# A change to a kernel

A Trainium2 kernel in raw Bass. Each change is traced through the code before it is run; then its result is given, and at the end why.

## The inputs

From the reference program:

~~~python
D_MODEL = 1024
BATCH = 1
SEQ = 256
DEPTH = 1
RET_HEADS = 4
RET_QK_DIM = 64
RET_V_DIM = 128
RET_CHUNK = 128
RET_WIDTH = RET_HEADS * RET_V_DIM
MOBA_HEADS = 8
MOBA_HEAD_DIM = 64
MOBA_WIDTH = MOBA_HEADS * MOBA_HEAD_DIM
MOBA_BLOCK = 256
MOBA_TOPK = 3
MOBA_QBLOCK = 64
REL_BUCKETS = 32
REL_MAX_DIST = 128
D_FF = -(-8 * D_MODEL // (3 * 256)) * 256
MIX_WIDTH = RET_WIDTH + MOBA_WIDTH
IN_COLS = 2 * RET_HEADS * RET_QK_DIM + 2 * RET_WIDTH + 3 * MOBA_WIDTH
EPS = 1e-6
ROPE_BASE = 10000.0
kernel_name = "hybrid_retention_moba_sandwich_block"
_drawn_inputs = setup_inputs
def setup_inputs(seed: int = 0) -> dict:
    key = jax.random.key(seed)
    ks = jax.random.split(key, 12)
    f32 = jnp.float32
    def w(k, shape, fan_in):
        return jax.random.normal(k, shape, f32) * fan_in ** -0.5
    def gain(k):
        return 1.0 + 0.02 * jax.random.normal(k, (DEPTH, D_MODEL), f32)
    return {
        "x": jax.random.normal(ks[0], (BATCH, SEQ, D_MODEL), f32),
        "w_in": w(ks[1], (DEPTH, D_MODEL, IN_COLS), D_MODEL),
        "w_out": w(ks[2], (DEPTH, MIX_WIDTH, D_MODEL), MIX_WIDTH),
        "pre_mix_norm": gain(ks[3]),
        "post_mix_norm": gain(ks[4]),
        "pre_ffn_norm": gain(ks[5]),
        "post_ffn_norm": gain(ks[6]),
        "rel_bias": 0.5 * jax.random.normal(ks[7], (REL_BUCKETS, MOBA_HEADS), f32),
        "w_gate": w(ks[8], (DEPTH, D_MODEL, D_FF), D_MODEL),
        "w_up": w(ks[9], (DEPTH, D_MODEL, D_FF), D_MODEL),
        "w_down": w(ks[10], (DEPTH, D_FF, D_MODEL), D_FF),
    }
def setup_inputs(seed=0):
    import zlib
    import numpy as np
    out = dict(_drawn_inputs(seed))
    spreads = {}
    factors = {'post_mix_norm': 3.484, 'pre_ffn_norm': 3.235, 'post_ffn_norm': 4.753}
    for name, (base, spread) in spreads.items():
        noise = np.random.default_rng([zlib.crc32(name.encode()), seed]).standard_normal(out[name].shape)
        drawn = base * np.exp(spread * noise) if base else spread * noise
        out[name] = __import__('jax').numpy.asarray(drawn.astype(out[name].dtype))
    for name, factor in factors.items():
        out[name] = (out[name] * factor).astype(out[name].dtype)
    return out
~~~

## The kernel

This version passes the check below. Parts that the changes do not touch are left out, as marked.

~~~python
import math
from contextlib import ExitStack
import numpy as np
import concourse.bass as bass
from concourse import mybir
F32 = mybir.dt.float32
F32R = mybir.dt.float32r
ALU = mybir.AluOpType
ACT = mybir.ActivationFunctionType
AX_X = mybir.AxisListType.X
P = 128
D = 1024
S = 256
NT = S // P
NK = D // P
RH, RD, RV = 4, 64, 128
MH, MD = 8, 64
MB = MH * MD // P
IN_COLS = 2 * RH * RD + 2 * RH * RV + 3 * MH * MD
DFF = -(-8 * D // (3 * 256)) * 256
EPS = 1e-6
BUCKETS, MAX_DIST = 32, 128
CW = 512
UNIT = 1024
RQK_COL, RV_COL, RG_COL, MQ_COL, MK_COL, MV_COL = range(6)
ORDER = [MQ_COL, MK_COL, MV_COL, RQK_COL, RV_COL, RG_COL]
NG = IN_COLS // CW
UPG = NK * CW // UNIT
KPU = UNIT // CW
N_IN = NG * UPG
WOUT_K = [4, 5, 6, 7, 0, 1, 2, 3]
N_OUT = len(WOUT_K)
FG = 256
NF = DFF // FG
GU = NK * 2 * FG // UNIT
DN = FG * D // (P * UNIT)
PER = GU + DN
RAW = 6
RING = 8
DRING = 4
HALVED = 3
LEAD = 5
LO_UNITS = {16: [], 17: [21], 18: [22], 19: [23, 24]}
MASKED = 1e30
REV = 2 * P + S // 2
Q_T, K_T, S0, RQK_T = 6, 9, 10, 18
PT_LAG, PV_LAG = 2, 3
RS_SLOT = {19: [0], 20: [1, 2], 21: [3]}
RS_BANK = [0, 0, 1, 0]
RPV_SLOT = {21: [0, 1], 22: [2, 3]}
MIX_T = 22
def backwards(ap):
    *outer, (step, n) = [list(d) for d in ap.ap]
    return bass.AP(ap.tensor, ap.offset + (n - 1) * step, [*outer, [-step, n]])
def hybrid_layer(nc, xt, x, g_in, g_post_mix, g_pre_ffn, g_post_ffn, rel_bias,
                 w_in, w_out, w_gu, w_dn, ident_c, rope_c, decay_c, bucket_c, bias_row, out):
    with ExitStack() as ctx:
        def sb(name, shape, dt=F32, scope=ctx):
            return scope.enter_context(nc.sbuf_tensor(name, shape, dt))
        def sem(name):
            return ctx.enter_context(nc.semaphore(name))
        raw = sb("raw", [P, RAW, UNIT])
        w_hi = sb("w_hi", [P, RING, UNIT], F32R)
        w_lo = sb("w_lo", [P, RING, UNIT], F32R)
        a_hi = sb("a_hi", [P, NK, S], F32R)
        a_lo = sb("a_lo", [P, NK, S], F32R)
        m_hi = sb("m_hi", [P, NK, S], F32R)
        m_lo = sb("m_lo", [P, NK, S], F32R)
        xs = sb("xs", [P, NT, D])
        xg = sb("xg", [P, NT, D])
        gm = sb("gm", [P, D])
        gp = sb("gp", [P, D])
        gf = sb("gf", [P, D])
        junk = sb("junk", [P, CW])
        ident = sb("ident", [P, P])
        gin = sb("gin", [P, NK])
        ms = sb("ms", [P, 4, NT, 2])
        va = sb("va", [P, 4, NT])
        rstd = sb("rstd", [P, 4, NT])
        nq = sb("nq", [P, NT])
        half = sb("half", [P, RH])
        warm = sb("warm", [P, RH])
        X_, MIX_, X1_, F_ = range(4)
        RET_ = 4
        FACTORS = [(what, t) for what in (X_, RET_, MIX_, X1_, F_) for t in range(NT)]
        with ExitStack() as attn:
            v = sb("v", [P, NT, CW], scope=attn)
            rv = sb("rv", [P, NT, CW], scope=attn)
            decay = sb("decay", [P, RH, 3 * P], scope=attn)
            rope = sb("rope", [P, NT, 3, RD // 2], scope=attn)
            lmin = sb("lmin", [P, NT, MH], scope=attn)
            esum = sb("esum", [P, NT, MH], scope=attn)
            erec = sb("erec", [P, NT, MH], scope=attn)
            rms4 = sb("rms4", [P, NT, RH], scope=attn)
            rs4 = sb("rs4", [P, NT, RH], scope=attn)
            with ExitStack() as early:
                xT = sb("xT", [P, NK, S], scope=early)
                qn = sb("qn", [P, NT, CW], scope=early)
                kn = sb("kn", [P, NT, CW], scope=early)
                rel = sb("rel", [BUCKETS + 1, MH], scope=early)
                bucket = sb("bucket", [BUCKETS + 1, REV], scope=early)
                brow = sb("brow", [MH, REV], scope=early)
            with ExitStack() as late:
                rot = sb("rot", [P, NT, CW], scope=late)
                rot_b = sb("rot_b", [P, CW], scope=late)
                rT = sb("rT", [P, 4, S], scope=late)
                rs = sb("rs", [P, RH, 3 * P], scope=late)
                with ExitStack() as mid:
                    bias = sb("bias", [P, MH, S], scope=mid)
                    qT = sb("qT", [P, MB, S], scope=mid)
                    kT = sb("kT", [P, MB, S], scope=mid)
                    pr = sb("pr", [P, 3, 3 * P], scope=mid)
# ... lines 113 to 125 left out
        bank01 = ctx.enter_context(nc.psum_tensor("bank01", [P, 2, CW], F32))
        bank23 = ctx.enter_context(nc.psum_tensor("bank23", [P, 2, CW], F32))
        bank45 = ctx.enter_context(nc.psum_tensor("bank45", [P, 2, CW], F32))
        bank67 = ctx.enter_context(nc.psum_tensor("bank67", [P, 2, CW], F32))
        pj = [bank01, bank23]
# ... lines 131 to 137 left out
        pf = [bank67, bank23]
        raw_half = [sem(f"raw_half{i}") for i in range(HALVED)]
        raw_loaded = [sem(f"raw_loaded{i}") for i in range(RAW)]
        warmed = sem("warmed")
        hi_half = sem("hi_half")
        lo_half = sem("lo_half")
        hi_ready = sem("hi_ready")
        lo_ready = sem("lo_ready")
        w_used = sem("w_used")
        d_used = sem("d_used")
        xt_loaded = [sem(f"xt_loaded{i}") for i in range(NK // KPU)]
        xt_first = sem("xt_first")
        gin_loaded = sem("gin_loaded")
        x_loaded = [sem(f"x_loaded{t}") for t in range(NT)]
        gm_loaded = sem("gm_loaded")
        gp_loaded = sem("gp_loaded")
        gf_loaded = sem("gf_loaded")
        ident_loaded = sem("ident_loaded")
        rope_loaded = sem("rope_loaded")
        decay_loaded = sem("decay_loaded")
        rel_loaded = sem("rel_loaded")
        rel_one = sem("rel_one")
        brow_done = sem("brow_done")
        brow_ready = sem("brow_ready")
        brow_stored = sem("brow_stored")
        bias_loaded = sem("bias_loaded")
        x_hi = sem("x_hi")
        x_lo = sem("x_lo")
        sq_done = sem("sq_done")
# ... lines 167 to 173 left out
        k_nat = sem("k_nat")
# ... lines 175 to 214 left out
        dn_done = sem("dn_done")
        f_done = sem("f_done")
        res_part = sem("res_part")
        res_ready = sem("res_ready")
        out_stored = sem("out_stored")
        def gu_n(g, s):
            return N_IN + N_OUT + GU + PER * (g - 1) + s
        def dn_n(g, j):
            if isinstance(g, int) and g == NF - 1:
                return N_IN + N_OUT + GU + PER * g + j
            return N_IN + N_OUT + GU + PER * g + GU + j
        assert PER == RAW
        def wait_raw(eng, n, rounds=0):
            eng.wait_ge(raw_loaded[n % RAW], 16 * rounds + 16 * (n // RAW + 1))
        def wait_factor(eng, what, t):
            eng.wait_ge(rstd_ready, FACTORS.index((what, t)) + 1)
        def wait_projection(eng, group, t):
            if t == 0:
                eng.wait_ge(proj_done, group + 1)
            else:
                eng.wait_ge(w_used, UPG * (group + 1))
        def wait_mixer(eng, t, c):
            if (t, c) == (1, 1):
                eng.wait_ge(w_used, N_IN + N_OUT)
            else:
                eng.wait_ge(wm_done, 2 * t + c + 1)
        def wait_gate_up(eng, g, t):
            if t == 0:
                eng.wait_ge(gu_done, g + 1)
            else:
                eng.wait_ge(w_used, GU * g + (N_IN + N_OUT + GU))
        def wait_down(eng, g, t):
            if t == 0:
                eng.wait_ge(dn_done, g + 1)
            else:
                eng.wait_ge(d_used, DN * g + DN)
        block = ctx.enter_context(nc.Block())
        @block.sync
        def _(sp):
            def load(n, slot, src):
                if not (isinstance(n, int) and n < RAW):
                    sp.wait_ge(lo_ready, n - RAW + 1)
                sp.dma_start(raw[:, slot, :], src).then_inc(raw_loaded[slot], 16)
            for n in range(N_IN):
                if n == 0:
                    sp.dma_start(xT[:, 0:1, :], xt[:, 0:1, :]).then_inc(xt_first, 16)
                elif n < NK // KPU:
                    sp.dma_start(xT[:, KPU * n:KPU * (n + 1), :], xt[:, KPU * n:KPU * (n + 1), :]
                                 ).then_inc(xt_loaded[n], 16)
                if 4 <= n < 4 + NT:
                    sp.dma_start(xs[:, n - 4, :], x[(n - 4) * P:(n - 3) * P, :]).then_inc(x_loaded[n - 4], 16)
                if n == 6:
                    sp.dma_start(ident[:, :], ident_c).then_inc(ident_loaded, 16)
                if n < HALVED:
                    for i in range(KPU):
                        sp.dma_start(raw[:, n, i * CW:(i + 1) * CW], w_in[n][:, i * CW:(i + 1) * CW]
                                     ).then_inc(raw_half[n] if i == 0 else raw_loaded[n], 16)
                        if (n, i) == (0, 0):
                            sp.dma_start(xT[:, 1:KPU, :], xt[:, 1:KPU, :]).then_inc(xt_loaded[0], 16)
                else:
                    load(n, n % RAW, w_in[n])
                if n == 10:
                    sp.dma_start(rope[:, :, :, :], rope_c).then_inc(rope_loaded, 16)
                if n == 12:
                    sp.dma_start(decay[:, :, :], decay_c).then_inc(decay_loaded, 16)
                if n == 14:
                    sp.dma_start(gp[:, :], g_pre_ffn.broadcast_to([P, D])).then_inc(gp_loaded, 16)
                if n == 16:
                    sp.dma_start(gm[:, :], g_post_mix.broadcast_to([P, D])).then_inc(gm_loaded, 16)
                if n == 18:
                    sp.dma_start(gf[:, :], g_post_ffn.broadcast_to([P, D])).then_inc(gf_loaded, 16)
            for i in range(N_OUT):
                load(N_IN + i, (N_IN + i) % RAW, w_out[i])
            base = N_IN + N_OUT
            for s in range(GU):
                load(base + s, (base + s) % RAW, w_gu[s])
            def group(g, n0):
                for s in range(GU):
                    load(gu_n(g, s), (n0 + s) % RAW, w_gu[GU * g + s])
                for j in range(DN):
                    load(dn_n(g - 1, j), (n0 + GU + j) % RAW, w_dn[DN * (g - 1) + j])
# ... lines 296 to 302 left out
            for t in range(NT):
                for c in range(2):
                    sp.wait_ge(res_ready, 2 * t + c + 1)
                    sp.dma_start(out[t * P:(t + 1) * P, c * CW:(c + 1) * CW],
                                 res[:, t, c * CW:(c + 1) * CW]).then_inc(out_stored, 16)
            sp.wait_ge(out_stored, 16 * 2 * NT)
        @block.gpsimd
        def _(pool):
            def factor(i):
                what, t = FACTORS[i]
                src = rms4[:, t, :] if what == RET_ else va[:, what, t:t + 1]
                dst = rs4[:, t, :] if what == RET_ else rstd[:, what, t:t + 1]
                pool.wait_ge(var_ready, i + 1)
                pool.tensor_tensor(dst, src, half[:, 0:src.shape[1]], ALU.pow).then_inc(rstd_ready, 1)
# ... lines 317 to 319 left out
            pool.wait_ge(half_ready, 1)
            pool.dma_start(rel[0:BUCKETS, :], rel_bias).then_inc(rel_loaded, 16)
            pool.dma_start(bucket[:, :], bucket_c).then_inc(rel_loaded, 16)
            for i in range(NT):
# ... lines 324 to 331 left out
            for t in range(NT):
                pool.wait_ge(x_loaded[t], 16)
                pool.tensor_tensor(xg[:, t, :], xs[:, t, :], gp[:, :], ALU.mult).then_inc(xg_ready, 1)
            pool.wait_ge(xg_ready, NT)
            pool.tensor_tensor(gp[:, :], gm[:, :], gp[:, :], ALU.mult).then_inc(xg_ready, 1)
            for what in (RET_, MIX_):
                for t in range(NT):
# ... lines 339 to 349 left out
        def _(act):
            def hi_in(n):
                wait_raw(act, n)
                if n >= RING:
                    act.wait_ge(w_used, n - RING + 1)
                act.activation(w_hi[:, n % RING, :], raw[:, n % RAW, :], ACT.Copy).then_inc(hi_ready, 1)
            squared = [0]
            def squares(what, t, c, src):
                if squared[0]:
                    act.wait_ge(sq_done, squared[0])
                squared[0] += 1
                act.activation(junk[:, 0:CW], src, ACT.Square, scale=1.0 / math.sqrt(D),
                               accum_out=ms[:, what, t, c:c + 1]).then_inc(sq_done, 1)
            act.dma_start(gin[:, :], g_in).then_inc(gin_loaded, 16)
            act.wait_ge(half_ready, 1)
            act.activation(warm[:, :], half[:, :], ACT.Copy).then_inc(warmed, 1)
            act.wait_ge(gin_loaded, 16)
            act.wait_ge(xt_first, 16)
            for i in range(NK // KPU):
                for k in range(KPU * i, KPU * (i + 1)):
                    if k == 1 or (k > 1 and k % KPU == 0):
                        act.wait_ge(xt_loaded[i], 16)
                    act.activation(a_hi[:, k, :], xT[:, k, :], ACT.Copy, scale=gin[:, k:k + 1]
                                   ).then_inc(x_hi, 1)
                    if i < HALVED:
                        cols = slice(k % KPU * CW, (k % KPU + 1) * CW)
                        if k % KPU == 0:
                            act.wait_ge(raw_half[i], 16)
                        else:
                            wait_raw(act, i)
                        act.activation(w_hi[:, i, cols], raw[:, i, cols], ACT.Copy
                                       ).then_inc(hi_half if k % KPU == 0 else hi_ready, 1)
                if i >= HALVED:
                    hi_in(i)
            hi_in(4)
            for t in range(NT):
                act.wait_ge(x_loaded[t], 16)
                for c in range(2):
                    squares(X_, t, c, xs[:, t, c * CW:(c + 1) * CW])
            act.wait_ge(brow_done, 1)
            act.activation(brow[:, :], wk[0:MH, 0, 0:REV], ACT.Copy).then_inc(brow_ready, 1)
            def rows_out(dst, group, scale, done):
                for t in range(NT):
                    wait_projection(act, group, t)
                    act.activation(dst[:, t, :], pj[group % 2][:, t, :], ACT.Copy,
                                   scale=scale(t)).then_inc(done, 1)
            def turned_out(dst, src, turned, done, order=lambda ap: ap):
                for t in range(NT):
                    act.wait_ge(turned, t + 1)
                    act.activation(dst[:, :, t * P:(t + 1) * P],
                                   order(src[:, t, :].rearrange("p (b i) -> p b i", i=P)), ACT.Copy
                                   ).then_inc(done, 1)
            def r_x(t):
                return rstd[:, X_, t:t + 1]
# ... lines 404 to 438 left out
            for t in range(NT):
                wait_projection(act, NG - 1, t)
                act.activation(gate[:, t, :], pj[1][:, t, :], ACT.Silu, scale=r_x(t)).then_inc(gate_ready, 1)
            for n in range(N_IN + LEAD, N_IN + N_OUT):
                hi_in(n)
# ... lines 444 to 450 left out
            def mixer_squares(t, c):
                wait_mixer(act, t, c)
                squares(MIX_, t, c, pm[t][:, c, :])
            def a_hi_part(t, c):
                act.wait_ge(hg_turned, 2 * t + c + 1)
                act.activation(a_hi[:, 4 * c:4 * c + 4, t * P:(t + 1) * P],
                               ph[:, c, :].rearrange("p (b i) -> p b i", i=P), ACT.Copy
                               ).then_inc(ahi_ready, 1)
            def x1_squares(t):
                for c in range(2):
                    act.wait_ge(x1_ready, 2 * t + c + 1)
                    squares(X1_, t, c, xs[:, t, c * CW:(c + 1) * CW])
# ... lines 463 to 468 left out
            def hi_gu(g, s, g0):
                n0 = gu_n(g0, s)
                wait_raw(act, n0, g - g0)
                a0 = N_IN + N_OUT + GU * g0 + s
                act.wait_ge(w_used, N_IN + N_OUT + GU * g + s - RING + 1)
                act.activation(w_hi[:, a0 % RING, :], raw[:, n0 % RAW, :], ACT.Copy).then_inc(hi_ready, 1)
            def hi_dn(g, j, g0):
                n0 = dn_n(g0, j)
                wait_raw(act, n0, g - g0)
                if not (isinstance(g, int) and DN * g + j < DRING):
                    act.wait_ge(d_used, DN * g + j - DRING + 1)
                act.activation(d_hi[:, (DN * g0 + j) % DRING, :], raw[:, n0 % RAW, :], ACT.Copy
                               ).then_inc(hi_ready, 1)
            def silu(g, t):
                wait_gate_up(act, g, t)
                if not (isinstance(g, int) and g == 0):
                    act.wait_ge(hid_ready[t], g)
                act.activation(sil[:, t, :], pg[:, t, 0:FG], ACT.Silu, scale=rstd[:, X1_, t:t + 1]
                               ).then_inc(sil_ready[t], 1)
            def h_hi_part(g, t):
                act.wait_ge(h_turned[t], g + 1)
                if not (isinstance(g, int) and g == 0):
                    wait_down(act, g - 1, t)
                act.activation(h_hi[:, t, :, :], pt[:, t, 0:FG].rearrange("p (b i) -> p b i", i=P),
                               ACT.Copy).then_inc(hhi_ready[t], 1)
            def group(g, g0, more=True):
                if more:
                    for s in range(GU - 1):
                        hi_gu(g + 1, s, g0 + 1)
                silu(g, 0)
                h_hi_part(g - 1, 1)
                if more:
                    hi_gu(g + 1, GU - 1, g0 + 1)
                for j in range(DN):
                    hi_dn(g, j, g0)
                silu(g, 1)
                h_hi_part(g, 0)
# ... lines 506 to 510 left out
            hi_gu(1, 2, 1)
            wait_factor(act, X1_, 0)
            silu(0, 0)
            hi_gu(1, 3, 1)
            x1_squares(1)
            hi_dn(0, 0, 0)
            wait_factor(act, X1_, 1)
            silu(0, 1)
            h_hi_part(0, 0)
# ... lines 520 to 531 left out
        def _(dve):
            steps = [0]
            def small(ins):
                steps[0] += 1
                ins.then_inc(stat, 1)
                dve.wait_ge(stat, steps[0])
            def lo_in(n):
                dve.wait_ge(hi_ready, n + 1)
                dve.tensor_tensor(w_lo[:, n % RING, :], raw[:, n % RAW, :],
                                  w_hi[:, n % RING, :].bitcast(F32), ALU.subtract).then_inc(lo_ready, 1)
            def factor(what, t, squared):
                dve.wait_ge(sq_done, squared)
                dve.tensor_scalar(va[:, what, t:t + 1], ms[:, what, t, 0:1], ms[:, what, t, 1:2], EPS,
                                  ALU.add, ALU.add).then_inc(var_ready, 1)
            dve.wait_ge(gin_loaded, 16)
            dve.wait_ge(xt_first, 16)
            for i in range(NK // KPU):
                for k in range(KPU * i, KPU * (i + 1)):
                    if k == 1 or (k > 1 and k % KPU == 0):
                        dve.wait_ge(xt_loaded[i], 16)
                    dve.wait_ge(x_hi, k + 1)
                    dve.scalar_tensor_tensor(out=a_lo[:, k, :], in0=xT[:, k, :], scalar=gin[:, k:k + 1],
                                             in1=a_hi[:, k, :].bitcast(F32), op0=ALU.mult,
                                             op1=ALU.subtract).then_inc(x_lo, 1)
                    if i < HALVED:
                        cols = slice(k % KPU * CW, (k % KPU + 1) * CW)
                        dve.wait_ge(hi_half if k % KPU == 0 else hi_ready, i + 1)
                        dve.tensor_tensor(w_lo[:, i, cols], raw[:, i, cols], w_hi[:, i, cols].bitcast(F32),
                                          ALU.subtract).then_inc(lo_half if k % KPU == 0 else lo_ready, 1)
                if i >= HALVED:
                    lo_in(i)
            lo_in(4)
            for t in range(NT):
                factor(X_, t, 2 * t + 2)
            wait_factor(dve, X_, NT - 1)
            dve.tensor_scalar(nq[:, :], rstd[:, X_, :], -1.0 / math.sqrt(MD), None, ALU.mult
                              ).then_inc(nq_ready, 1)
            def rotary(t):
                half = RD // 2
                r = rstd[:, X_, t:t + 1]
                src = pj[1][:, t, :].rearrange("p (n d) -> p n d", d=half)
                halves = pj[1][:, t, :].rearrange("p (n a d) -> p n a d", a=2, d=half)
                turned = rot_b[:, :].rearrange("p (n a d) -> p n a d", a=2, d=half)
                def table(i, n):
                    return rope[:, t, i:i + 1, :].broadcast_to([P, n, half])
# ... lines 577 to 585 left out
            def logits(h):
                dve.wait_ge(s_done, h + 1)
                if h >= 3:
                    dve.wait_ge(pt_done, h - 2)
                for t, (a, b) in enumerate([(0, P), (P, 3 * P)]):
                    ins = dve.tensor_tensor_reduce(out=pr[:, h % 3, a:b], in0=wk[:, 0, a:b],
                                                   in1=bias[:, h, P - t * P:S], scale=1.0,
                                                   scalar=3.0e38, op0=ALU.add, op1=ALU.min,
                                                   accum_out=lmin[:, t, h:h + 1])
                ins.then_inc(l_ready, 1)
            for u in range(N_IN):
                if 0 <= u - (S0 + 1) < MH:
# ... lines 598 to 620 left out
                if u == S0 + PV_LAG + MH:
# ... lines 622 to 624 left out
                    for t in range(NT):
                        dve.tensor_tensor(mix[:, t, CW:D].rearrange("p (h e) -> p h e", e=MD),
                                          po[:, t, :].rearrange("p (h e) -> p h e", e=MD),
                                          erec[:, t, :].unsqueeze(2).broadcast_to([P, MH, MD]),
                                          ALU.mult).then_inc(mix_ready, 1)
                if u > S0 + PT_LAG + MH:
                    lo_in(u + LEAD)
                if u == MIX_T + 1:
# ... lines 633 to 645 left out
                    for t in range(NT):
                        wait_factor(dve, RET_, t)
                        dve.tensor_tensor(ret[:, t, :].rearrange("p (h e) -> p h e", e=RV),
                                          ro[:, t, :].rearrange("p (h e) -> p h e", e=RV),
                                          rs4[:, t, :].unsqueeze(2).broadcast_to([P, RH, RV]),
                                          ALU.mult).then_inc(ret_ready, 1)
            for t in range(NT):
                dve.wait_ge(gate_ready, t + 1)
# ... lines 654 to 666 left out
            def scaled(t):
# ... lines 668 to 683 left out
                for c in range(2):
                    cols = slice(c * CW, (c + 1) * CW)
                    dve.scalar_tensor_tensor(out=xg[:, t, cols], in0=mix[:, t, cols],
                                             scalar=rstd[:, MIX_, t:t + 1], in1=xg[:, t, cols],
                                             op0=ALU.mult, op1=ALU.add).then_inc(hg_ready, 1)
            def a_lo_part(t, c):
                dve.wait_ge(ahi_ready, 2 * t + c + 1)
                dve.tensor_tensor(a_lo[:, 4 * c:4 * c + 4, t * P:(t + 1) * P],
                                  ph[:, c, :].rearrange("p (b i) -> p b i", i=P),
                                  a_hi[:, 4 * c:4 * c + 4, t * P:(t + 1) * P].bitcast(F32), ALU.subtract
                                  ).then_inc(alo_ready, 1)
            def residual(t):
                for c in range(2):
                    cols = slice(c * CW, (c + 1) * CW)
                    dve.scalar_tensor_tensor(out=mix[:, t, cols], in0=pm[t][:, c, :],
                                             scalar=rstd[:, MIX_, t:t + 1], in1=gm[:, cols],
                                             op0=ALU.mult, op1=ALU.mult).then_inc(mixn_ready, 1)
            dve.wait_ge(gm_loaded, 16)
            scaled(0)
            scaled(1)
            def lo_gu(g, s, g0):
                n0 = gu_n(g0, s)
                slot = (N_IN + N_OUT + GU * g0 + s) % RING
                dve.wait_ge(hi_ready, gu_n(g, s) + 1)
                dve.tensor_tensor(w_lo[:, slot, :], raw[:, n0 % RAW, :], w_hi[:, slot, :].bitcast(F32),
                                  ALU.subtract).then_inc(lo_ready, 1)
            def lo_dn(g, j, g0):
                n0 = dn_n(g0, j)
                slot = (DN * g0 + j) % DRING
                dve.wait_ge(hi_ready, dn_n(g, j) + 1)
                dve.tensor_tensor(d_lo[:, slot, :], raw[:, n0 % RAW, :], d_hi[:, slot, :].bitcast(F32),
                                  ALU.subtract).then_inc(lo_ready, 1)
            def hidden(g, t):
                dve.wait_ge(sil_ready[t], g + 1)
                if not (isinstance(g, int) and g == 0):
                    dve.wait_ge(h_turned[t], g)
                dve.scalar_tensor_tensor(out=hid[:, t, :], in0=pg[:, t, FG:2 * FG],
                                         scalar=rstd[:, X1_, t:t + 1], in1=sil[:, t, :],
                                         op0=ALU.mult, op1=ALU.mult).then_inc(hid_ready[t], 1)
            def h_lo_part(g, t):
                dve.wait_ge(hhi_ready[t], g + 1)
                dve.tensor_tensor(h_lo[:, t, :, :], pt[:, t, 0:FG].rearrange("p (b i) -> p b i", i=P),
                                  h_hi[:, t, :, :].bitcast(F32), ALU.subtract).then_inc(hlo_ready[t], 1)
            def group(g, g0, more=True):
                if more:
                    for s in range(GU - 1):
                        lo_gu(g + 1, s, g0 + 1)
                hidden(g, 0)
                h_lo_part(g - 1, 1)
                if more:
                    lo_gu(g + 1, GU - 1, g0 + 1)
                for j in range(DN):
                    lo_dn(g, j, g0)
                hidden(g, 1)
                h_lo_part(g, 0)
            residual(0)
            a_lo_part(1, 0)
            lo_gu(1, 0, 1)
            a_lo_part(1, 1)
            residual(1)
            lo_gu(1, 1, 1)
            factor(X1_, 0, 10)
            lo_gu(1, 2, 1)
            hidden(0, 0)
            lo_gu(1, 3, 1)
            factor(X1_, 1, 12)
            lo_dn(0, 0, 0)
            hidden(0, 1)
            h_lo_part(0, 0)
            lo_dn(0, 1, 0)
            group(1, 1)
            with dve.Fori(2, NF - 2, 2) as g:
                group(g, 2)
                group(g + 1, 3)
            group(NF - 1, NF - 1, more=False)
            h_lo_part(NF - 1, 1)
            dve.wait_ge(gf_loaded, 16)
            for t in range(NT):
# ... lines 762 to 771 left out
                for c in range(2):
                    cols = slice(c * CW, (c + 1) * CW)
                    dve.scalar_tensor_tensor(out=res[:, t, cols], in0=res[:, t, cols],
                                             scalar=rstd[:, F_, t:t + 1], in1=xs[:, t, cols],
                                             op0=ALU.mult, op1=ALU.add).then_inc(res_ready, 1)
        @block.tensor
        def _(pe):
            def product(acc, hi, lo, wh, wl, first, last):
                pe.matmul(acc, hi, wh, start=first, stop=False)
                pe.matmul(acc, hi, wl, start=False, stop=False)
                return pe.matmul(acc, lo, wh, start=False, stop=last)
            def tile(t):
                return slice(t * P, (t + 1) * P)
            def turn(dst, src, blocks, done):
                for b in range(blocks):
                    ins = pe.transpose(dst[:, b * P:(b + 1) * P], src[:, b * P:(b + 1) * P], ident[:, :])
                ins.then_inc(done, 1)
            def first_unit(u):
                for i in range(KPU):
                    k, cols = KPU * u + i, slice(i * CW, (i + 1) * CW)
                    pe.wait_ge(hi_half if i == 0 else hi_ready, u + 1)
                    for t in range(NT):
                        pe.matmul(pj[0][:, t, :], a_hi[:, k, tile(t)], w_hi[:, u, cols],
                                  start=(k == 0), stop=False)
                    pe.wait_ge(x_lo, k + 1)
                    for t in range(NT):
                        pe.matmul(pj[0][:, t, :], a_lo[:, k, tile(t)], w_hi[:, u, cols],
                                  start=False, stop=False)
                    pe.wait_ge(lo_half if i == 0 else lo_ready, u + 1)
                    for t in range(NT):
                        ins = pe.matmul(pj[0][:, t, :], a_hi[:, k, tile(t)], w_lo[:, u, cols],
                                        start=False, stop=False)
                ins.then_inc(w_used, 1)
            def head_rows(h):
                return slice(64 * (h % 2), 64 * (h % 2) + 64)
            for u in range(N_IN):
                g, s = divmod(u, UPG)
                if u < HALVED:
                    first_unit(u)
                else:
                    pe.wait_ge(lo_ready, u + 1)
                for t in range(0 if u < HALVED else NT):
                    if s == 0:
                        if g == 2:
# ... lines 816 to 822 left out
                    for i in range(KPU):
                        k = KPU * s + i
                        if g == 0 and t == 0:
                            pe.wait_ge(x_lo, k + 1)
                        ins = product(pj[g % 2][:, t, :], a_hi[:, k, tile(t)], a_lo[:, k, tile(t)],
                                      w_hi[:, u % RING, i * CW:(i + 1) * CW],
                                      w_lo[:, u % RING, i * CW:(i + 1) * CW],
                                      first=(k == 0), last=(k == NK - 1))
                    if s == UPG - 1 and t == 0:
                        ins.then_inc(proj_done, 1)
                if u >= HALVED:
                    ins.then_inc(w_used, 1)
                if u == 1:
                    pe.wait_ge(rel_one, 1)
# ... lines 837 to 867 left out
                if 0 <= u - (S0 + PV_LAG) < MH:
# ... lines 869 to 875 left out
                    pe.matmul(po[:, 1, cols], pT[:, h % 2, 2 * P:3 * P], v[:, 1, cols],
                              start=False, stop=True).then_inc(pv_done, 1)
                if u == RQK_T:
                    for t in range(NT):
                        pe.wait_ge(rot_ready, t + 1)
                        turn(bank23[:, t, :], rot[:, t, :], 4, r_turned)
                for h in RS_SLOT.get(u, []):
# ... lines 883 to 888 left out
                    else:
                        pe.wait_ge(rs_ready, 1 if h == 1 else 2)
                    pe.matmul(wk[:, RS_BANK[h], 0:2 * P], rT[rows, 2 + b, tile(0)], rT[rows, b, :],
                              start=True, stop=True)
                    pe.matmul(wk[:, RS_BANK[h], 2 * P:3 * P], rT[rows, 2 + b, tile(1)],
                              rT[rows, b, tile(1)], start=True, stop=True).then_inc(rs_done, 1)
                for h in RPV_SLOT.get(u, []):
                    cols = slice(h * RV, (h + 1) * RV)
# ... lines 897 to 901 left out
                    pe.matmul(ro[:, 1, cols], rs[:, h, 2 * P:3 * P], rv[:, 1, cols],
                              start=False, stop=True).then_inc(ro_done, 1)
                if u == MIX_T:
                    for t, b in ((0, 1), (1, 0)):
                        pe.wait_ge(mix_ready, t + 1)
                        pe.wait_ge(rs_ready, 3 if b else 4)
                        turn(wk[:, b, :], mix[:, t, CW:D], 4, mix_turned)
            def mixer(t, part, c, between=None):
                for i in range(4 * part, 4 * part + 4):
                    k, n = WOUT_K[i], N_IN + i
                    if t == 0:
                        pe.wait_ge(lo_ready, n + 1)
                    ins = product(pm[t][:, c, :], m_hi[:, k, tile(t)], m_lo[:, k, tile(t)],
                                  w_hi[:, n % RING, c * CW:(c + 1) * CW],
                                  w_lo[:, n % RING, c * CW:(c + 1) * CW],
                                  first=(i == 0), last=(i == N_OUT - 1))
                    if t == 1 and c == 1:
                        ins.then_inc(w_used, 1)
                    if between and i == 4 * part + 1:
                        between()
# ... lines 922 to 935 left out
            def turn_scaled(t, c):
                pe.wait_ge(hg_ready, 2 * t + c + 1)
                if t == 1:
                    pe.wait_ge(alo_ready, c + 1)
                turn(ph[:, c, :], xg[:, t, c * CW:(c + 1) * CW], 4, hg_turned)
# ... lines 941 to 943 left out
            def gate_up(g, t, g0, hook=None):
                if not (isinstance(g, int) and g == 0):
                    pe.wait_ge(hid_ready[t], g)
                for s in range(GU):
                    a0 = N_IN + N_OUT + GU * g0 + s
                    if t == 0:
                        pe.wait_ge(lo_ready, (gu_n(g, s) if g0 else N_IN + N_OUT + s) + 1)
                    for i in range(KPU):
                        k = KPU * s + i
# ... lines 953 to 958 left out
                    if t == 1:
                        ins.then_inc(w_used, 1)
                    elif s == GU - 1:
                        ins.then_inc(gu_done, 1)
                    if hook:
                        hook(s)
            def turn_hidden(g, t):
                pe.wait_ge(hid_ready[t], g + 1)
                if not (isinstance(g, int) and g == 0):
                    pe.wait_ge(hlo_ready[t], g)
                turn(pt[:, t, :], hid[:, t, :], DN, h_turned[t])
            def down(g, t, g0, last=False):
                pe.wait_ge(hlo_ready[t], g + 1)
                if g0 == 0:
                    pe.wait_ge(x1_ready, 2 * t + 2)
                for c in range(2):
                    for j in range(DN):
                        slot = (DN * g0 + j) % DRING
                        if t == 0 and c == 0:
                            pe.wait_ge(lo_ready, dn_n(g, j) + 1)
                        ins = product(pf[t][:, c, :], h_hi[:, t, j, :], h_lo[:, t, j, :],
                                      d_hi[:, slot, c * CW:(c + 1) * CW],
                                      d_lo[:, slot, c * CW:(c + 1) * CW],
                                      first=(g0 == 0 and j == 0), last=(last and j == DN - 1))
                        if t == 1 and c == 1 and not last:
                            ins.then_inc(d_used, 1)
                    if last:
                        ins.then_inc(f_done, 1)
                if t == 0 and not last:
                    ins.then_inc(dn_done, 1)
            def group(g, g0):
                gate_up(g, 0, g0)
                turn_hidden(g - 1, 1)
                down(g - 1, 0, g0 - 1)
                gate_up(g, 1, g0)
                turn_hidden(g, 0)
                down(g - 1, 1, g0 - 1)
            def scaled_hook(s):
                if s >= 2:
                    turn_scaled(1, s - 2)
# ... lines 999 to 1009 left out
def _bucket(n):
    exact = BUCKETS // 2
    far = exact + (np.log(np.maximum(n, 1).astype(np.float32) / np.float32(exact))
                   / np.float32(math.log(MAX_DIST / exact)) * np.float32(BUCKETS - exact)).astype(np.int32)
    return np.where(n < exact, n, np.minimum(far, BUCKETS - 1))
def _constants():
# ... lines 1016 to 1025 left out
    decay = np.ascontiguousarray(decay.transpose(1, 0, 2)).astype(np.float32)
    n = S - 1 - np.arange(REV)
    bucket = np.zeros((BUCKETS + 1, REV), np.float32)
    past = n >= 0
    bucket[_bucket(np.maximum(n, 0))[past], np.arange(REV)[past]] = -1.0
    bucket[BUCKETS, ~past] = MASKED
    return {"ident_c": ident, "rope_c": rope, "decay_c": decay, "bucket_c": bucket}
def _laid_out(i):
    def a(name):
        return np.asarray(i[name])
    x = a("x")[0]
    w_in = a("w_in")[0].reshape(UPG, KPU, P, NG, CW)[:, :, :, ORDER]
    gate = a("w_gate")[0].reshape(GU, KPU, P, NF, FG)
    up = a("w_up")[0].reshape(GU, KPU, P, NF, FG)
    return {
        "xt": x.T.reshape(NK, P, S).transpose(1, 0, 2),
        "x": x,
        "g_in": a("pre_mix_norm")[0].reshape(NK, P).T,
        "g_post_mix": a("post_mix_norm"),
        "g_pre_ffn": a("pre_ffn_norm"),
        "g_post_ffn": a("post_ffn_norm"),
        "rel_bias": a("rel_bias"),
        "w_in": w_in.transpose(3, 0, 2, 1, 4).reshape(N_IN, P, UNIT),
        "w_out": a("w_out")[0].reshape(NK, P, D)[WOUT_K],
        "w_gu": np.stack([gate, up], 4).transpose(3, 0, 2, 1, 4, 5).reshape(NF * GU, P, UNIT),
        "w_dn": a("w_down")[0].reshape(NF * DN, P, D),
    }
def kernel(**inputs):
    import concourse.bacc as bacc
    from concourse.bass_utils import run_bass_kernel_spmd
    arrays = {k: np.ascontiguousarray(v) for k, v in {**_laid_out(inputs), **_constants()}.items()}
    nc = bacc.Bacc("TRN2", target_bir_lowering=False, num_devices=1)
    args = {k: nc.dram_tensor(f"in_{k}", v.shape, mybir.dt.from_np(v.dtype), kind="ExternalInput").ap()
            for k, v in arrays.items()}
    args["bias_row"] = nc.dram_tensor("bias_row", (MH, REV), F32, kind="Internal").ap()
    args["out"] = nc.dram_tensor("out", (S, D), F32, kind="ExternalOutput").ap()
    hybrid_layer(nc, **args)
    r = run_bass_kernel_spmd(nc, [{f"in_{k}": v for k, v in arrays.items()}], core_ids=[0])
    return r.results[0]["out"].reshape(1, S, D)
~~~

## The check

Each version is built for the chip and then run in the instruction-level simulator with its race detector on. The run must end, and the outputs must be finite and agree with the reference within bounds. A version can fail by a data race, a semaphore race, a deadlock, NaN or inf, wrong values, a read of memory that it has not written, or a refusal by the build. The simulator fills memory that was never written with NaN and refuses most reads of bytes that still belong to an earlier tile.

## Change 1, to the kernel above

~~~diff
--- before.py
+++ after.py
@@ -52,7 +52,7 @@
 def backwards(ap):
     *outer, (step, n) = [list(d) for d in ap.ap]
     return bass.AP(ap.tensor, ap.offset + (n - 1) * step, [*outer, [-step, n]])
-def hybrid_layer(nc, xt, x, g_in, g_post_mix, g_pre_ffn, g_post_ffn, rel_bias,
+def hybrid_layer(nc, xt, x, g_post_mix, g_pre_ffn, g_post_ffn, rel_bias,
                  w_in, w_out, w_gu, w_dn, ident_c, rope_c, decay_c, bucket_c, bias_row, out):
     with ExitStack() as ctx:
         def sb(name, shape, dt=F32, scope=ctx):
@@ -73,7 +73,6 @@
         gf = sb("gf", [P, D])
         junk = sb("junk", [P, CW])
         ident = sb("ident", [P, P])
-        gin = sb("gin", [P, NK])
         ms = sb("ms", [P, 4, NT, 2])
         va = sb("va", [P, 4, NT])
         rstd = sb("rstd", [P, 4, NT])
@@ -94,7 +93,7 @@
             rms4 = sb("rms4", [P, NT, RH], scope=attn)
             rs4 = sb("rs4", [P, NT, RH], scope=attn)
             with ExitStack() as early:
-                xT = sb("xT", [P, NK, S], scope=early)
+                xT = sb("xT", [P, NK + NK * S], scope=early)
                 qn = sb("qn", [P, NT, CW], scope=early)
                 kn = sb("kn", [P, NT, CW], scope=early)
                 rel = sb("rel", [BUCKETS + 1, MH], scope=early)
@@ -147,7 +146,6 @@
         d_used = sem("d_used")
         xt_loaded = [sem(f"xt_loaded{i}") for i in range(NK // KPU)]
         xt_first = sem("xt_first")
-        gin_loaded = sem("gin_loaded")
         x_loaded = [sem(f"x_loaded{t}") for t in range(NT)]
         gm_loaded = sem("gm_loaded")
         gp_loaded = sem("gp_loaded")
@@ -224,6 +222,15 @@
                 return N_IN + N_OUT + GU + PER * g + j
             return N_IN + N_OUT + GU + PER * g + GU + j
         assert PER == RAW
+        def gain(k):
+            return xT[:, k:k + 1]
+        def x_block(k):
+            return xT[:, NK + k * S:NK + (k + 1) * S]
+        def wait_x_block(eng, k):
+            if k == 0:
+                eng.wait_ge(xt_first, 16)
+            elif k == 1 or k % KPU == 0:
+                eng.wait_ge(xt_loaded[k // KPU], 16)
         def wait_raw(eng, n, rounds=0):
             eng.wait_ge(raw_loaded[n % RAW], 16 * rounds + 16 * (n // RAW + 1))
         def wait_factor(eng, what, t):
@@ -255,12 +262,10 @@
                 if not (isinstance(n, int) and n < RAW):
                     sp.wait_ge(lo_ready, n - RAW + 1)
                 sp.dma_start(raw[:, slot, :], src).then_inc(raw_loaded[slot], 16)
+            def load_x(k0, k1, done):
+                a, b = (NK + k0 * S if k0 else 0), NK + k1 * S
+                sp.dma_start(xT[:, a:b], xt[:, a:b]).then_inc(done, 16)
             for n in range(N_IN):
-                if n == 0:
-                    sp.dma_start(xT[:, 0:1, :], xt[:, 0:1, :]).then_inc(xt_first, 16)
-                elif n < NK // KPU:
-                    sp.dma_start(xT[:, KPU * n:KPU * (n + 1), :], xt[:, KPU * n:KPU * (n + 1), :]
-                                 ).then_inc(xt_loaded[n], 16)
                 if 4 <= n < 4 + NT:
                     sp.dma_start(xs[:, n - 4, :], x[(n - 4) * P:(n - 3) * P, :]).then_inc(x_loaded[n - 4], 16)
                 if n == 6:
@@ -269,8 +274,13 @@
                     for i in range(KPU):
                         sp.dma_start(raw[:, n, i * CW:(i + 1) * CW], w_in[n][:, i * CW:(i + 1) * CW]
                                      ).then_inc(raw_half[n] if i == 0 else raw_loaded[n], 16)
-                        if (n, i) == (0, 0):
-                            sp.dma_start(xT[:, 1:KPU, :], xt[:, 1:KPU, :]).then_inc(xt_loaded[0], 16)
+                        if n == 0:
+                            load_x(i, i + 1, xt_first if i == 0 else xt_loaded[0])
+                        elif i == 0:
+                            load_x(KPU * n, KPU * (n + 1), xt_loaded[n])
+                elif n < NK // KPU:
+                    load_x(KPU * n, KPU * (n + 1), xt_loaded[n])
+                    load(n, n % RAW, w_in[n])
                 else:
                     load(n, n % RAW, w_in[n])
                 if n == 10:
@@ -360,17 +370,10 @@
                 squared[0] += 1
                 act.activation(junk[:, 0:CW], src, ACT.Square, scale=1.0 / math.sqrt(D),
                                accum_out=ms[:, what, t, c:c + 1]).then_inc(sq_done, 1)
-            act.dma_start(gin[:, :], g_in).then_inc(gin_loaded, 16)
             act.wait_ge(half_ready, 1)
             act.activation(warm[:, :], half[:, :], ACT.Copy).then_inc(warmed, 1)
-            act.wait_ge(gin_loaded, 16)
-            act.wait_ge(xt_first, 16)
             for i in range(NK // KPU):
                 for k in range(KPU * i, KPU * (i + 1)):
-                    if k == 1 or (k > 1 and k % KPU == 0):
-                        act.wait_ge(xt_loaded[i], 16)
-                    act.activation(a_hi[:, k, :], xT[:, k, :], ACT.Copy, scale=gin[:, k:k + 1]
-                                   ).then_inc(x_hi, 1)
                     if i < HALVED:
                         cols = slice(k % KPU * CW, (k % KPU + 1) * CW)
                         if k % KPU == 0:
@@ -379,6 +382,8 @@
                             wait_raw(act, i)
                         act.activation(w_hi[:, i, cols], raw[:, i, cols], ACT.Copy
                                        ).then_inc(hi_half if k % KPU == 0 else hi_ready, 1)
+                    wait_x_block(act, k)
+                    act.activation(a_hi[:, k, :], x_block(k), ACT.Copy, scale=gain(k)).then_inc(x_hi, 1)
                 if i >= HALVED:
                     hi_in(i)
             hi_in(4)
@@ -543,21 +548,18 @@
                 dve.wait_ge(sq_done, squared)
                 dve.tensor_scalar(va[:, what, t:t + 1], ms[:, what, t, 0:1], ms[:, what, t, 1:2], EPS,
                                   ALU.add, ALU.add).then_inc(var_ready, 1)
-            dve.wait_ge(gin_loaded, 16)
-            dve.wait_ge(xt_first, 16)
             for i in range(NK // KPU):
                 for k in range(KPU * i, KPU * (i + 1)):
-                    if k == 1 or (k > 1 and k % KPU == 0):
-                        dve.wait_ge(xt_loaded[i], 16)
-                    dve.wait_ge(x_hi, k + 1)
-                    dve.scalar_tensor_tensor(out=a_lo[:, k, :], in0=xT[:, k, :], scalar=gin[:, k:k + 1],
-                                             in1=a_hi[:, k, :].bitcast(F32), op0=ALU.mult,
-                                             op1=ALU.subtract).then_inc(x_lo, 1)
                     if i < HALVED:
                         cols = slice(k % KPU * CW, (k % KPU + 1) * CW)
                         dve.wait_ge(hi_half if k % KPU == 0 else hi_ready, i + 1)
                         dve.tensor_tensor(w_lo[:, i, cols], raw[:, i, cols], w_hi[:, i, cols].bitcast(F32),
                                           ALU.subtract).then_inc(lo_half if k % KPU == 0 else lo_ready, 1)
+                    wait_x_block(dve, k)
+                    dve.wait_ge(x_hi, k + 1)
+                    dve.scalar_tensor_tensor(out=a_lo[:, k, :], in0=x_block(k), scalar=gain(k),
+                                             in1=a_hi[:, k, :].bitcast(F32), op0=ALU.mult,
+                                             op1=ALU.subtract).then_inc(x_lo, 1)
                 if i >= HALVED:
                     lo_in(i)
             lo_in(4)
@@ -741,8 +743,8 @@
             lo_gu(1, 0, 1)
             a_lo_part(1, 1)
             residual(1)
+            factor(X1_, 0, 10)
             lo_gu(1, 1, 1)
-            factor(X1_, 0, 10)
             lo_gu(1, 2, 1)
             hidden(0, 0)
             lo_gu(1, 3, 1)
@@ -790,16 +792,17 @@
                 for i in range(KPU):
                     k, cols = KPU * u + i, slice(i * CW, (i + 1) * CW)
                     pe.wait_ge(hi_half if i == 0 else hi_ready, u + 1)
+                    pe.wait_ge(x_hi, k + 1)
                     for t in range(NT):
                         pe.matmul(pj[0][:, t, :], a_hi[:, k, tile(t)], w_hi[:, u, cols],
                                   start=(k == 0), stop=False)
+                    pe.wait_ge(lo_half if i == 0 else lo_ready, u + 1)
+                    for t in range(NT):
+                        pe.matmul(pj[0][:, t, :], a_hi[:, k, tile(t)], w_lo[:, u, cols],
+                                  start=False, stop=False)
                     pe.wait_ge(x_lo, k + 1)
                     for t in range(NT):
-                        pe.matmul(pj[0][:, t, :], a_lo[:, k, tile(t)], w_hi[:, u, cols],
-                                  start=False, stop=False)
-                    pe.wait_ge(lo_half if i == 0 else lo_ready, u + 1)
-                    for t in range(NT):
-                        ins = pe.matmul(pj[0][:, t, :], a_hi[:, k, tile(t)], w_lo[:, u, cols],
+                        ins = pe.matmul(pj[0][:, t, :], a_lo[:, k, tile(t)], w_hi[:, u, cols],
                                         start=False, stop=False)
                 ins.then_inc(w_used, 1)
             def head_rows(h):
@@ -1038,9 +1041,9 @@
     gate = a("w_gate")[0].reshape(GU, KPU, P, NF, FG)
     up = a("w_up")[0].reshape(GU, KPU, P, NF, FG)
     return {
-        "xt": x.T.reshape(NK, P, S).transpose(1, 0, 2),
+        "xt": np.concatenate([a("pre_mix_norm")[0].reshape(NK, P).T,
+                              x.T.reshape(NK, P, S).transpose(1, 0, 2).reshape(P, NK * S)], 1),
         "x": x,
-        "g_in": a("pre_mix_norm")[0].reshape(NK, P).T,
         "g_post_mix": a("post_mix_norm"),
         "g_pre_ffn": a("pre_ffn_norm"),
         "g_post_ffn": a("post_ffn_norm"),
~~~

### Trace

1. The diff, in order.
 - Signature: `g_in` is removed.
 - Top-level SBUF: `gin` [P, NK], 32 bytes per partition, is removed.
 - `early`: `xT` goes from [P, NK, S] to [P, NK + NK * S], 8192 to 8224 bytes per partition.
 - Semaphore `gin_loaded` is removed.
 - New helpers `gain`, `x_block` and `wait_x_block`; the last uses `xt_first` and `xt_loaded`.
 - Sync: `load_x` is added, and x loads now follow the first half of each weight unit.
 - Scalar: the `gin` DMA and its wait go. `w_hi` is written before `a_hi`.
 - Vector: `w_lo` is written before `a_lo`. `factor(X1_, 0, 10)` moves ahead of `lo_gu(1, 1, 1)`.
 - Tensor `first_unit`: a wait on `x_hi` is added, and the `w_lo` matmuls precede the `a_lo` matmuls.
 - Host: `xt` becomes [P, 8 + 2048], gains first.

2. Layout of `xt`. `gain(k)` is column k and `x_block(k)` is columns 8 + 256k to 8 + 256(k+1). The host concatenates `reshape(NK, P).T` (128 by 8) with `reshape(P, NK * S)`, so block k sits at the same columns. `load_x(0, 1)` copies columns 0 to 264, which is the gains and block 0. `load_x(1, 2)` copies 264 to 520. `load_x(2, 4)` copies 520 to 1032, and `load_x(6, 8)`, at n=3, ends at 2056. There is no gap and no overlap.

3. Waits on `xT`. k=0 waits for `xt_first` at 16, k=1 for `xt_loaded[0]`, k=2 for `xt_loaded[1]`, and k=3 is covered by k=2 on the same engine. k=4 and k=6 wait for `xt_loaded[2]` and `[3]`. Each semaphore has one DMA adding 16, so no other increment can meet the wait. The gains come with block 0, for which both ACT and DVE wait in `wait_x_block(…, 0)`. The gain remains a [P, 1] fp32 SBUF operand, legal as an ACT scale and as a DVE pointer scalar.

4. Can the new orders in ACT, DVE and PE deadlock?
 - ACT at i=0: `raw_half[0]`, `w_hi` half 0 (`hi_half`=1), block 0, `a_hi` 0 (`x_hi`=1). Then `raw_loaded[0]`, `w_hi` half 1 (`hi_ready`=1), `a_hi` 1 (`x_hi`=2).
 - DVE: `hi_half`≥1, `w_lo` half; then `x_hi`≥1, `a_lo` (`x_lo`=1). It follows ACT's order.
 - PE: `hi_half`≥1 and `x_hi`≥1, then `lo_half`≥1, then `x_lo`≥1. Without the added `x_hi` wait, `hi_half` would no longer cover `a_hi`; with it, the read is covered.
 - For u=2, k=5 the waits are `hi_ready`≥3, `x_hi`≥6, `lo_ready`≥3, `x_lo`≥6, and all are produced.
 - For u=3 PE waits for `lo_ready`≥4 and `x_lo`≥7, 8. `a_lo` k follows `x_hi`≥k+1, so `a_hi` is covered too.
 The first matmul of each bank keeps `start=(k == 0)`, and the sum only changes order. `w_used` rides on the last matmul of the unit, and the Trainium skill (TensorE) states that matmuls complete in program order. This closes.

5. `factor(X1_, 0, 10)` now precedes `lo_gu(1, 1, 1)`. The count is 4 squares for X, 4 for MIX and 2 for X1 t=0, which is 10. Could ACT need `lo_gu(1, 1)` first? Printed ACT lines put `hi_gu(1, 2, 1)` before `wait_factor(act, X1_, 0)`. `gu_n(1, 2)` = 24+8+4+2 = 38, in raw slot 2, whose load waits for `lo_ready` ≥ 33. `lo_gu(1, 1)` only brings `lo_ready` to 38. The lines just before, 506 to 510, are left out. Any `hi_gu(1, 1)` there needs unit 37, loaded after `lo_ready`≥32. No cycle appears.

6. Space and placement. `late` and `mid` exceed `early`, so the total does not grow. Placement needs more care, because `early` is closed before `late` opens and both start at the same offset, called B, after `rs4`. Removing `gin` moves B for both alike. Offsets from B, bytes per partition:
 - `late`: `rot` 0–4096, `rot_b` 4096–6144, `rT` 6144–10240, `rs` (4·384·4 = 6144) 10240–16384. Then `mid` opens: `bias` 16384–24576, `qT` 24576–28672, and so on.
 - `early` before: `xT` 0–8192, `qn` 8192–12288, `kn` 12288–16384, `rel` 16384–16416, `bucket` to 17952, `brow` to 19488.
 - `early` after: `xT` 0–8224, `qn` 8224–12320, `kn` 12320–16416, `rel` 16416–16448, `bucket` to 17984, `brow` to 19520.
 Formerly `kn` ended exactly where `bias` began. Now `kn` bytes 16384–16416 are also the first 32 bytes of `bias`: `kn[:, 1, 504:512]` is `bias[:, 0, 0:8]`. The other changed edges create no new pair: `xT` already met `rT`, `qn` already met `rT` and `rs`, and `brow` stays inside `bias`.

7. Does anything order the two users of those bytes? `kn` belongs to group 1 (`MK_COL`), units 4 to 7. The helper `rows_out` writes it on ACT after `wait_projection(act, group, t)`; for t=1 that is `w_used` ≥ 8. PE reads `kn` for the transpose at K_T = 9. `bias` is filled by DMA through the row chain: `rel_one` at u=1, `brow_done`, ACT writes `brow` and increments `brow_ready`, then `brow_stored`, then `bias_loaded`. The DMA issue lines fall in left-out parts.
 What that chain had to protect in the passing layout was `rel`, `bucket` and `brow`, all finished by `brow_stored`. `kn` shared no byte with `bias`, so no ordering with `kn` was needed, and the diff adds none. ACT issues the `brow` copy before the projection copies, and the chain starts at u=1. The row chain and the projection of units 4 to 7 therefore run beside each other on different queues. No printed line makes the DMA wait for `w_used`≥8 or for the PE transposes, or makes ACT wait for `bias_loaded`.

8. Would the clash be harmless? `logits(0)` at t=1 reads `bias[:, h, P - t * P:S]` = `bias[:, 0, 0:256]`, which includes the eight shared columns. If the DMA lands first, key values replace the head 0 bias there. If it lands between the `kn` write and the transpose, K gets bias values in the last eight dimensions of head 7 for the second 128 rows. DVE waits on `s_done`, which follows the `kn` transpose, but that does not order the DMA write against the ACT write. The two writers are unordered, and every order short of DMA after transpose also damages values.

9. Weighing. The operand layout, the split x loads, the swapped engine orders and the moved factor all close. The 32-byte growth of `xT` pushes `kn` onto the start of `bias`, and the ACT write and PE read of `kn` have no visible order with the `bias` DMA. With the race detector on, this should be reported as a data race. If a hidden wait happens to order the DMA first, `logits(0)` would read bytes of `bias` that `kn` has overwritten, a read that the simulator should refuse. A pass needs a hidden wait for the `kn` transposes or a non-stack placement. The forecast is a data race.

Verdict before the run: it fails with a data race (chance of passing: 8 in 100).

### Result

The version failed with a data race.

~~~text
RaceCondition: Single-core race (core 0)
WRITE(kn) without proper synchronization with prior op WRITE(bias) that updates bias_loaded to 16, but this WRITE only waited on bias_loaded >= 0. The prior op is SDMA packets on SWDGE queue 0 (qPoolDynamic) engines 0,1,2,3,4,5,6,7,8,9,10,11,12,13,14,15 (#3 on engine 0).
Prior Instruction I-321 :  PL DMACopy wait:S[brow_stored]>=16 out=[dt.float32@bias_set:[[2048, 128], [256, 8], [1, 256]]] in=[dt.float32@bias_row_set:[[1, 128], [384, 8], [1, 256]]] queue=qPoolDynamic mode=Copy oob_is_err=True cce_op=AluOpType.bypass single_packet=False ant_dge_precooked=False  update:S[bias_loaded]+=16
Current Instruction I-435 : ACT Activation wait:S[w_used]>=8 out=[dt.float32@kn_set+512:[[1024, 128], [1, 512]]] in=[dt.float32@bank23_set+512:[[1024, 128], [1, 512]], 0, dt.float32@rstd_set+1:[[8, 128], [1, 1]], 0] func=ActivationFunctionType.Copy  update:S[k_nat]++1
~~~

## Trying a fix

Steps 6 and 7 found it: I-435's `w_used` >= 8 ACT write of `kn` half 1 meets I-321, the Pool-queue write of `bias` that raises `bias_loaded` to 16. The repair must separate their 32 bytes; moving the 32-byte `rs4` into `late` does so without padding.

~~~diff
--- before.py
+++ after.py
@@ -92,5 +92,4 @@
             erec = sb("erec", [P, NT, MH], scope=attn)
             rms4 = sb("rms4", [P, NT, RH], scope=attn)
-            rs4 = sb("rs4", [P, NT, RH], scope=attn)
             with ExitStack() as early:
                 xT = sb("xT", [P, NK + NK * S], scope=early)
@@ -101,4 +100,5 @@
                 brow = sb("brow", [MH, REV], scope=early)
             with ExitStack() as late:
+                rs4 = sb("rs4", [P, NT, RH], scope=late)
                 rot = sb("rot", [P, NT, CW], scope=late)
                 rot_b = sb("rot_b", [P, CW], scope=late)
~~~

`early` starts 32 bytes lower, so `kn` again ends where `bias` begins; `late` needs no extra total. The new overlap is `rs4` with the gains. Pool writes `rs4` only after `var_ready` reaches 3, past all `a_lo` work, which follows every `a_hi` read, so that is ordered. A left-out allocation in `attn` after `late` would start 32 bytes lower and could meet `rs4`; that and a hidden second fault remain the risks. Chance of passing: 87 in 100.

The patched version passed the check.

The run confirms that the patched layout builds and passes; it was not run on a chip. The patch cures the fault: `kn` and `bias` no longer share bytes, and it adds no wait. It keeps all of the change and accepts a new overlap of `rs4` with the gains in `xT`, which the `x_hi` and `var_ready` waits order. The line that raises `var_ready` to 3 is left out, so this order is only partly shown in the printed code. The forecast's worry about a left-out allocation did not show as a failure. The sentence that the repair must separate the 32 bytes is too strict: a wait that makes the `bias` DMA follow the `kn` transposes would also order the pair.

## Why change 1 failed

The rule that decides is that two writes to the same bytes need an order between them; it comes from the message, and the addresses come from the code. Before the change only placement protected `kn`. A chip could be harmed too: the Trainium skill (the architecture overview) says that engines synchronize only through semaphores, and only a DMA that lands after the `kn` transpose does no harm.

The trace in hindsight. The forecast was right. Steps 6 and 7 decided it: the 32-byte overlap recounts exactly, and the run reported that pair. Step 1 is false in "x loads now follow the first half of each weight unit". At n=0 block 1 follows the second half, and at n=3 the x load precedes the whole unit; nothing rested on this. Steps 7 and 9 left open a hidden wait between the DMA and `kn`; the message settles that there is none before this write. Step 8's damaged values were not run, and the transpose side relied on partly left-out PE lines. The patched version passed, so no second fault showed.

To carry over. When a tensor grows or moves in one of two scopes that share space, recompute the byte ranges of that tensor and of every tensor whose address shifts with it against the tensors of the other scope. For each new overlapping pair, find the wait that orders their accesses, even if the total space does not grow.
